# A change to a kernel

A Trainium2 kernel in Tile. Each change is traced through the code before it is run; then its result is given, and at the end why.

## The inputs

From the reference program:

~~~python
D_MODEL = 1024
BATCH = 1
SEQ = 512
DEPTH = 1
GRID_W = 64
CTX_LEN = 256
N_HEADS = 4
D_KEY = D_MODEL // 2
D_VAL = D_MODEL
HEAD_K = D_KEY // N_HEADS
HEAD_V = D_VAL // N_HEADS
DECAY_RANK = 16
DECAY_TAU = 16.0
CHUNK = 64
D_CONV = D_MODEL
CONV_W = 3
D_FF = ((-(-8 * D_MODEL // 3)) + 255) // 256 * 256
EPS = 1e-6
IN_SPLITS = (D_KEY, D_KEY, D_VAL, D_VAL, 2 * DECAY_RANK, D_CONV, D_CONV, D_CONV, D_MODEL, D_MODEL)
N_IN = sum(IN_SPLITS)
kernel_name = "hybrid_gla_shortconv_dit_block"
_drawn_inputs = setup_inputs
def setup_inputs(seed: int = 0) -> dict:
    key = jax.random.key(seed)
    ks = jax.random.split(key, 20)
    nrm = lambda k, shape, s: jax.random.normal(k, shape, jnp.float32) * s
    return {
        "x": nrm(ks[0], (BATCH, SEQ, D_MODEL), 1.0),
        "c": nrm(ks[1], (BATCH, D_MODEL), 1.0),
        "ctx": nrm(ks[2], (BATCH, CTX_LEN, D_MODEL), 1.0),
        "c_ctx": nrm(ks[3], (D_MODEL,), 1.0),
        "w_ada": nrm(ks[4], (DEPTH, D_MODEL, 6 * D_MODEL), 0.5 * D_MODEL ** -0.5),
        "b_ada": nrm(ks[5], (DEPTH, 6 * D_MODEL), 0.01),
        "g_mix": 1.0 + nrm(ks[6], (DEPTH, D_MODEL), 0.02),
        "w_in": nrm(ks[7], (DEPTH, D_MODEL, N_IN), D_MODEL ** -0.5),
        "w_dec_up": nrm(ks[8], (DEPTH, 2, DECAY_RANK, D_KEY), DECAY_RANK ** -0.5),
        "b_dec": nrm(ks[9], (DEPTH, 2, D_KEY), 0.1),
        "g_head": 1.0 + nrm(ks[10], (DEPTH, HEAD_V), 0.02),
        "w_gla_out": nrm(ks[11], (DEPTH, D_VAL, D_MODEL), D_VAL ** -0.5),
        "w_conv": nrm(ks[12], (DEPTH, CONV_W, D_CONV), CONV_W ** -0.5),
        "w_conv_out": nrm(ks[13], (DEPTH, D_CONV, D_MODEL), D_CONV ** -0.5),
        "w_mix_out": nrm(ks[14], (DEPTH, D_MODEL, D_MODEL), D_MODEL ** -0.5),
        "g_ffn": 1.0 + nrm(ks[15], (DEPTH, D_MODEL), 0.02),
        "w_ffn_in": nrm(ks[16], (DEPTH, D_MODEL, 2 * D_FF), D_MODEL ** -0.5),
        "w_ffn_out": nrm(ks[17], (DEPTH, D_FF, D_MODEL), D_FF ** -0.5),
        "g_final": 1.0 + nrm(ks[18], (D_MODEL,), 0.02),
    }
def setup_inputs(seed=0):
    import zlib
    import numpy as np
    out = dict(_drawn_inputs(seed))
    spreads = {}
    factors = {'ctx': 14.554,
     'c_ctx': 22.611,
     'b_ada': 4.45,
     'g_mix': 6.622,
     'w_dec_up': 3.214,
     'b_dec': 64.0,
     'g_head': 176.717,
     'g_ffn': 64.0,
     'g_final': 23.818}
    for name, (base, spread) in spreads.items():
        noise = np.random.default_rng([zlib.crc32(name.encode()), seed]).standard_normal(out[name].shape)
        drawn = base * np.exp(spread * noise) if base else spread * noise
        out[name] = __import__('jax').numpy.asarray(drawn.astype(out[name].dtype))
    for name, factor in factors.items():
        out[name] = (out[name] * factor).astype(out[name].dtype)
    return out
~~~

## The kernel

This version passes the check below. Parts that the changes do not touch are left out, as marked.

~~~python
from contextlib import ExitStack
import concourse.bass as bass
import concourse.tile as tile
from concourse import mybir
from concourse._compat import with_exitstack
from concourse.masks import make_identity
F32 = mybir.dt.float32
F32R = mybir.dt.float32r
BF16 = mybir.dt.bfloat16
U8 = mybir.dt.uint8
AF = mybir.ActivationFunctionType
ALU = mybir.AluOpType
PSUM = bass.MemoryType.PSUM
P = 128
D = 1024
KT = D // P
T = 512
TC = 256
NT = T // P
NC_ = TC // P
H = 4
HV = 256
CH = 64
DFF = 2816
FT = DFF // P
EPS = 1e-6
INV_TAU = 1.0 / 16.0
# ... lines 28 to 34 stand in the diff
                 w_ffn_in, w_ffn_out, g_final, out):
    nc = tc.nc
    x, ctxt, out = x[0], ctxt[0], out[0]
    w_ada, w_in, w_gla_out, w_conv_out, w_mix_out = (w[0] for w in (w_ada, w_in, w_gla_out, w_conv_out, w_mix_out))
    w_ffn_in, w_ffn_out = w_ffn_in[0], w_ffn_out[0]
    cst = ctx.enter_context(tc.tile_pool(name="cst", bufs=1))
    wp = ctx.enter_context(tc.tile_pool(name="wp", bufs=3))
# ... lines 42 to 49 stand in the diff
        return ep.tile(list(shape), dt, tag="ux", name=name, bufs=NX)
    def bank(name, shape=(P, 512)):
        return ps.tile(list(shape), F32, tag="ps", name=name, bufs=3)
    def gbank(name, shape=(P, 512)):
        return ps.tile(list(shape), F32, tag="pg", name=name, bufs=5)
    def f32(ap):
        return ap.bitcast(F32)
    def split(src, hi, lo):
        nc.scalar.copy(hi, src)
        nc.vector.tensor_sub(lo, src, f32(hi))
    def raw_unit(src, name):
        a, b = src.shape[0] // P, src.shape[1]
        r = wp.tile([P, a, b], F32, tag="raw", name=f"r_{name}", bufs=4)
        nc.sync.dma_start(r, src.rearrange("(a p) b -> p a b", p=P))
        return r
    def split_raw(r, name):
        shp = list(r.shape)
        hi = wp.tile(shp, F32R, tag="whi", name=f"h_{name}", bufs=4)
        lo = wp.tile(shp, F32R, tag="wlo", name=f"l_{name}", bufs=4)
        split(r, hi, lo)
        return hi, lo
    class Slab:
        def __init__(self, w, c0, n, name, k0=0, k1=KT):
            per = 1024 // n
            self.u = []
            for k in range(k0, k1, per):
                e = min(k + per, k1)
                hl = split_raw(raw_unit(w[k * P:e * P, c0:c0 + n], f"{name}_{k}"), f"{name}_{k}")
                self.u += [(hl, i) for i in range(e - k)]
            self.k0 = k0
        def at(self, k, cs):
            (hi, lo), i = self.u[k - self.k0]
            return hi[:, i, cs], lo[:, i, cs]
    def mm3(o, a, b, start, stop):
# ... lines 84 to 95 stand in the diff
    zeros = cst.tile([P, T], BF16, name="zeros")
    nc.vector.memset(zeros, 0.0)
    masks = []
    for d in range(2):
        m = u2(f"m{d}")
        s = 1 if d == 0 else -1
        nc.gpsimd.memset(m, 1.0)
        nc.gpsimd.affine_select(out=m[:, :P], in_=m[:, :P], compare_op=ALU.is_ge, fill=0.0, base=0,
                                pattern=[[s, P]], channel_multiplier=-s)
        mk = cst.tile([P, NT, P], U8, name=f"mask{d}")
# ... lines 106 to 182 stand in the diff
        for k in range(KT):
            mm3(o[:, lo:lo + n], slab.at(k, slice(j * P, (j + 1) * P)),
                (rhs[k][0][:, lo:lo + n], rhs[k][1][:, lo:lo + n]), k == 0, k == KT - 1)
        return o
    wdu = cst.tile([P, 512], F32R, name="wdu")
    wraw = u2("wraw")
    whi_ = u2("wdhi", F32R)
    for d in range(2):
        for r in range(4):
            nc.sync.dma_start(wraw[d * 64 + r * 16:d * 64 + r * 16 + 16, :], w_dec_up[0, d])
    nc.vector.tensor_copy(whi_, wraw)
    for d in range(2):
        a = d * 64
        nc.vector.tensor_copy(wdu[a:a + 32, :], f32(whi_)[a:a + 32, :])
        nc.vector.tensor_sub(wdu[a + 32:a + 64, :], wraw[a + 32:a + 64, :], f32(whi_)[a + 32:a + 64, :])
    ddT = cst.tile([P, TC + T], F32R, name="ddT")
    gp = tc.alloc_tile_pool(name="gp", bufs=1)
    og = []
    def g3(name, bufs, dt=F32, tag="g3"):
        return gp.tile([P, TC + T], dt, tag=tag, name=name, bufs=bufs)
    TP = []
    for d in range(2):
        t = gp.tile([P, NT, P], F32, name=f"TP{d}")
        nc.vector.memset(t, 0.0)
        TP.append(t)
    for hd in range(H):
        n = HV + 32 if hd == 0 else HV
        units = []
        per = 1024 // n
        for k in range(0, KT, per):
            e = min(k + per, KT)
            r = wp.tile([P, e - k, n], F32, tag="raw", name=f"r_v{hd}_{k}", bufs=4)
            nc.sync.dma_start(r[:, :, :HV], w_in[k * P:e * P, CV + hd * HV:CV + (hd + 1) * HV].rearrange("(a p) b -> p a b", p=P))
            if hd == 0:
                nc.sync.dma_start(r[:, :, HV:], w_in[k * P:e * P, CD:CD + 32].rearrange("(a p) b -> p a b", p=P))
            hi, lo = split_raw(r, f"v{hd}_{k}")
            units += [(hi[:, i, :], lo[:, i, :]) for i in range(e - k)]
        v = []
        for i in range(NC_ + NT):
            o = bank(f"v{hd}_{i}")
            for k in range(KT):
                a = hc[k] if i < NC_ else h[k]
                j = (i if i < NC_ else i - NC_) * P
                a = (a[0][:, j:j + P], a[1][:, j:j + P])
                mm3(o[:, :n], a, units[k], k == 0, k == KT - 1)
            t = gp.tile([P, HV], F32, tag="v", name=f"v{hd}_{i}", bufs=12)
            nc.scalar.copy(t, o[:, :HV])
            v.append(t)
            if hd == 0:
                st = gp.tile([P, 2, 2, 2, 16], F32, tag="st", name=f"st{i}", bufs=2)
                ddr = o[:, HV:HV + 32].rearrange("p (d r) -> p d r", d=2)
                ddh = gp.tile([P, 2, 16], F32R, tag="ddh", name=f"ddh{i}", bufs=2)
                nc.vector.tensor_copy(ddh, ddr)
                for m in range(2):
                    nc.vector.tensor_copy(st[:, :, m, 0, :], f32(ddh))
                    nc.vector.tensor_sub(st[:, :, m, 1, :], ddr, f32(ddh))
                tp = bank(f"ddt{i}")
                nc.tensor.transpose(tp[:, :P], st.rearrange("p a b c d -> p (a b c d)"), ident)
                nc.vector.tensor_copy(ddT[:, i * P:(i + 1) * P], tp[:, :P])
        r = []
        for q in range(2):
            t = wp.tile([P, 4, 256], F32, tag="raw", name=f"r_kq{hd}_{q}", bufs=4)
            nc.sync.dma_start(t[:, :, 0:P], w_in[q * 512:(q + 1) * 512, CK + hd * P:CK + (hd + 1) * P].rearrange("(a p) b -> p a b", p=P))
            nc.sync.dma_start(t[:, :, P:], w_in[q * 512:(q + 1) * 512, CQ + hd * P:CQ + (hd + 1) * P].rearrange("(a p) b -> p a b", p=P))
            r.append(split_raw(t, f"kq{hd}_{q}"))
        kq = Slab.__new__(Slab)
        kq.u, kq.k0 = [(r[k // 4], k % 4) for k in range(KT)], 0
        kT = g3(f"kT{hd}", 2, tag="kT")
        o = proj(kq, 0, f"kc{hd}", rhs=hc, n=TC)
        nc.scalar.copy(kT[:, :TC], o[:, :TC])
        o = proj(kq, 0, f"kl{hd}")
        nc.scalar.copy(kT[:, TC:], o)
        o = proj(kq, 1, f"q{hd}")
        qT = gp.tile([P, T], F32, tag="qT", name=f"qT{hd}", bufs=2)
        nc.vector.tensor_scalar_mul(qT, o, QSCALE)
        oacc = []
        for i in range(2):
            oacc.append(gbank(f"o{hd}{i}", (P, 2, HV)))
            nc.tensor.matmul(oacc[i].rearrange("p s c -> p (s c)"), zeros[:, :P], zeros, start=True, stop=False)
        t1s, las = [], []
        for d in range(2):
            bd = vec[:, R_BD + d * H + hd:R_BD + d * H + hd + 1]
            nbd = nbdec[:, d * H + hd:d * H + hd + 1]
            t1, la = g3(f"t1_{hd}{d}", 4), g3(f"la_{hd}{d}", 4)
            for (o0, n_) in ((0, TC), (TC, T)):
                z = gbank(f"z{hd}{d}{o0}")
                nc.tensor.matmul(z[:, :n_], wdu[d * 64:(d + 1) * 64, hd * P:(hd + 1) * P], ddT[d * 64:(d + 1) * 64, o0:o0 + n_],
                                 start=True, stop=True)
                nc.scalar.activation(t1[:, o0:o0 + n_], z[:, :n_], AF.Abs, bias=bd)
                nc.scalar.activation(la[:, o0:o0 + n_], z[:, :n_], AF.Relu, bias=nbd, scale=-1.0)
            nc.scalar.activation(t1, t1, AF.Exp, scale=-1.0)
            t1s.append(t1)
            las.append(la)
        for d in range(2):
            nc.scalar.activation(t1s[d], t1s[d], AF.Ln, bias=1.0)
            nc.vector.tensor_add(las[d], las[d], t1s[d])
        for d in range(2):
            la = las[d]
            b = g3(f"b_{hd}{d}", 4)
            if d == 0:
                nc.vector.tensor_tensor_scan(b, smask, la, 0.0, ALU.mult, ALU.add)
                mid, last = CH // 2 - 1, CH - 1
                first_half, second_half = 0, 1
            else:
                nc.vector.tensor_tensor_scan(b[:, ::-1], smask, la[:, ::-1], 0.0, ALU.mult, ALU.add)
# ... lines 288 to 290 left out
            NCH = (TC + T) // CH
            NLC = T // CH
            lat = bc[:, TC // CH:, :]
            X1 = gp.tile([P, NLC, CH], F32, tag="g2", name=f"X1_{hd}{d}", bufs=6)
            nc.vector.tensor_tensor(X1, lat, lat[:, :, mid:mid + 1].broadcast_to([P, NLC, CH]), ALU.subtract)
            k2 = g3(f"k2_{hd}{d}", 4)
            k2c = k2.rearrange("p (n c) -> p n c", c=CH)
            nc.vector.tensor_tensor(k2c, bc, bc[:, :, last:last + 1].broadcast_to([P, NCH, CH]), ALU.subtract)
            q1 = gp.tile([P, T], F32, tag="g2", name=f"q1_{hd}{d}", bufs=6)
            k1 = gp.tile([P, T], F32, tag="g2", name=f"k1_{hd}{d}", bufs=6)
            q2 = gp.tile([P, T], F32, tag="g2", name=f"q2_{hd}{d}", bufs=6)
            X1f = X1.rearrange("p n c -> p (n c)")
            nc.scalar.activation(q1, X1f, AF.Exp, scale=-INV_TAU)
            nc.scalar.activation(k1, X1f, AF.Exp, scale=INV_TAU)
            nc.scalar.activation(q2, b[:, TC:], AF.Exp, scale=-INV_TAU)
            nc.scalar.activation(k2, k2, AF.Exp, scale=INV_TAU)
            ed = sm.tile([P, NCH], F32, tag="ed", name=f"ed{hd}{d}")
            nc.scalar.activation(ed, bc[:, :, last], AF.Exp, scale=-INV_TAU)
            nc.vector.tensor_mul(q1, q1, qT)
            nc.vector.tensor_mul(k1, k1, kT[:, TC:])
            nc.vector.tensor_mul(q2, q2, qT)
            nc.vector.tensor_mul(k2, k2, kT)
            F = gbank(f"F{hd}{d}", (P, NT, P))
            nc.tensor.matmul(F.rearrange("p s c -> p (s c)"), zeros[:, :P], zeros, start=True, stop=True)
            HC = CH // 2
            for s_ in range(NT):
                for c_ in range(2):
                    for hf in range(2):
                        ko = c_ * CH + hf * HC
                        q0, q1_ = (c_ * CH, (c_ + 1) * CH) if hf == first_half else (ko, ko + HC)
                        nc.tensor.matmul(F[ko:ko + HC, s_, q0:q1_], k1[:, s_ * P + ko:s_ * P + ko + HC],
                                         q1[:, s_ * P + q0:s_ * P + q1_], start=True, stop=True)
                ko, qo = first_half * CH, second_half * CH
                nc.tensor.matmul(F[ko:ko + CH, s_, qo:qo + CH], k2[:, TC + s_ * P + ko:TC + s_ * P + ko + CH],
                                 q2[:, s_ * P + qo:s_ * P + qo + CH], start=True, stop=True)
            nc.vector.copy_predicated(TP[d], masks[d], F)
            ed2 = ed.rearrange("p (s a) -> p s a", a=2)
            NS = NCH // 2
            q2p = q2.rearrange("p (s a c) -> p s a c", a=2, c=CH)
            k2p = k2.rearrange("p (s a c) -> p s a c", a=2, c=CH)
            nc.vector.tensor_tensor(q2p[:, :, second_half, :], q2p[:, :, second_half, :],
                                    ed2[:, NC_:, first_half:first_half + 1].broadcast_to([P, NT, CH]), ALU.mult)
            nc.vector.tensor_tensor(k2p[:, :, first_half, :], k2p[:, :, first_half, :],
                                    ed2[:, :, second_half:second_half + 1].broadcast_to([P, NS, CH]), ALU.mult)
            dec = sm.tile([P, NS], F32, tag="dec", name=f"dec{hd}{d}")
            nc.vector.tensor_tensor(dec, ed2[:, :, 0], ed2[:, :, 1], ALU.mult)
            order = list(range(NS)) if d == 0 else [1, 0] + list(range(NS - 1, NC_ - 1, -1))
            S = None
            for idx, s_ in enumerate(order):
                if s_ >= NC_:
                    i = s_ - NC_
                    nc.tensor.matmul(oacc[i // 2][:, i % 2, :], q2[:, i * P:(i + 1) * P], S, start=False, stop=False)
                if idx == NS - 1:
                    break
                tp = gbank(f"kt{hd}{d}{s_}")
                nc.tensor.transpose(tp[:, :P], k2[:, s_ * P:(s_ + 1) * P], ident)
                kt = gp.tile([P, P], F32, tag="kt", name=f"kt{hd}{d}{s_}", bufs=4)
                nc.scalar.copy(kt, tp[:, :P])
                kv = gbank(f"kv{hd}{d}{s_}")
                nc.tensor.matmul(kv[:, :HV], kt, v[s_], start=True, stop=True)
                Sn = gp.tile([P, HV], F32, tag="S", name=f"S{hd}{d}{s_}", bufs=4)
                if S is None:
                    nc.vector.tensor_copy(Sn, kv[:, :HV])
                else:
                    nc.vector.scalar_tensor_tensor(Sn, S, dec[:, s_:s_ + 1], kv[:, :HV], ALU.mult, ALU.add)
                S = Sn
        pf = gp.tile([P, T], F32, tag="g2", name=f"pf{hd}", bufs=6)
        nc.vector.tensor_add(pf, TP[0].rearrange("p s c -> p (s c)"), TP[1].rearrange("p s c -> p (s c)"))
        ss = sm.tile([P, NT], F32, tag="sso", name=f"sso{hd}")
        ops = []
        for s_ in range(NT):
            o = oacc[s_ // 2][:, s_ % 2, :]
            sl = slice(s_ * P, (s_ + 1) * P)
            nc.tensor.matmul(o, pf[:, sl], v[NC_ + s_], start=False, stop=s_ % 2 == 1)
            ops.append(o)
        for s_ in range(NT):
            junk = gp.tile([P, HV], F32, tag="junk", name=f"ju{hd}{s_}")
            nc.scalar.activation(junk, ops[s_], AF.Square, accum_out=ss[:, s_:s_ + 1])
        r = rstd_of(ss, NT, HV, f"o{hd}")
        ot = [gbank(f"ot{hd}{j}") for j in range(2)]
        for s_ in range(NT):
            on = gp.tile([P, HV], F32, tag="on", name=f"on{hd}{s_}", bufs=2)
            nc.scalar.mul(on, ops[s_], r[:, s_:s_ + 1])
            for j in range(2):
                nc.tensor.transpose(ot[j][:, s_ * P:(s_ + 1) * P], on[:, j * P:(j + 1) * P], ident)
        for j in range(2):
            t = u2(f"og{hd}{j}")
            nc.vector.tensor_scalar_mul(t, ot[j], vec[:, R_GH + j:R_GH + j + 1])
            og.append(t)
    for hd in range(H):
        sl_ = Slab(w_in, CG + hd * HV, HV, f"g{hd}")
        for j in range(2):
            o = proj(sl_, j, f"g{hd}_{j}")
            t = u2(f"sg{hd}_{j}")
            nc.scalar.activation(t, o, AF.Silu)
            nc.vector.tensor_mul(og[2 * hd + j], og[2 * hd + j], t)
    mg = []
    for pr in range(KT // 2):
        sl_ = Slab(w_in, CGB + pr * 256, 256, f"gb{pr}")
        for j in range(2):
            o = proj(sl_, j, f"gb{pr}{j}")
            t = u2(f"m{pr}{j}")
            nc.scalar.activation(t, o, AF.Sigmoid)
# ... lines 394 to 432 stand in the diff
            o = proj(sl_, j, f"cc{pr}{j}")
# ... lines 434 to 440 stand in the diff
            ct = 2 * pr + j
            o = proj(sl_, j, f"ch{pr}{j}")
            t = ux(f"u{ct}", F32, (P, ROWS, GW))
            nc.vector.tensor_mul(t, o.rearrange("p (r w) -> p r w", w=GW), ccs[j].rearrange("p (r w) -> p r w", w=GW))
            uc = ux(f"uc{ct}", F32, (P, ROWS, GW))
            w_ = [vec[:, R_WC + i * KT + ct:R_WC + i * KT + ct + 1] for i in range(3)]
            nc.vector.tensor_scalar_mul(uc, t, w_[1])
# ... lines 448 to 454 stand in the diff
            t = ux(f"cbu{pr}{j}")
            nc.vector.tensor_mul(t, o, ucs[j].rearrange("p r w -> p (r w)"))
            hi, lo = ux(f"cuh{pr}{j}", F32R), ux(f"cul{pr}{j}", F32R)
# ... lines 458 to 463 stand in the diff
            nc.vector.tensor_mul(mg[2 * pr + j], o, mg[2 * pr + j])
    oghl = []
    for i, t in enumerate(og):
        hi, lo = ux(f"ogh{i}", F32R), ux(f"ogl{i}", F32R)
        split(t, hi, lo)
# ... lines 469 to 474 stand in the diff
            o = proj(sl_, j, f"ga{pr}{j}")
            t = ux(f"sa{pr}{j}")
            nc.scalar.activation(t, o, AF.Sigmoid)
            sa.append(t)
        sl_ = Slab(w_gla_out, pr * 256, 256, f"go{pr}")
        for j in range(2):
            i = 2 * pr + j
            o = proj(sl_, j, f"yg{pr}{j}", rhs=oghl)
            t = ux(f"yg{pr}{j}")
            nc.vector.tensor_mul(t, o, sa[j])
            nc.vector.tensor_add(t, t, mg[i])
# ... lines 486 to 497 stand in the diff
    for t in range(NT):
        xt = [u2(f"x1_{t}{i}") for i in range(2)]
        for i in range(2):
            nc.sync.dma_start(xt[i], x[t * P:(t + 1) * P, i * 512:(i + 1) * 512])
# ... lines 502 to 576 stand in the diff
def kernel(**inputs):
    import numpy as _np
    import concourse.bacc as _bacc
    import concourse.tile as _tile
    from concourse import mybir as _mybir
    from concourse.bass_utils import run_bass_kernel_spmd as _run
    nc = _bacc.Bacc("TRN2", target_bir_lowering=False, num_devices=1, dynamic_dma_scratch_size=1024)
    arrays, args = {}, []
    for name in _INS:
        a = _np.ascontiguousarray(inputs[name])
        arrays[f"in_{name}_dram"] = a
        args.append(nc.dram_tensor(f"in_{name}_dram", a.shape, _mybir.dt.from_np(a.dtype), kind="ExternalInput").ap())
    for i, (shape, dtype) in enumerate(_OUTS):
        dt = _mybir.dt.from_np(_np.dtype(dtype))
        args.append(nc.dram_tensor(f"out_{i}_dram", shape, dt, kind="ExternalOutput").ap())
    with _tile.TileContext(nc) as tc:
        hybrid_block(tc, *args)
    r = _run(nc, [arrays], core_ids=[0])
    return r.results[0]["out_0_dram"]
~~~

## The check

Each version is built for the chip and then run in the instruction-level simulator with its race detector on. The run must end, and the outputs must be finite and agree with the reference within bounds. A version can fail by a data race, a semaphore race, a deadlock, NaN or inf, wrong values, a read of memory that it has not written, or a refusal by the build. The simulator fills memory that was never written with NaN and refuses most reads of bytes that still belong to an earlier tile. Tile gives a tile its slot at its first write; tiles of one tag take their slots in the order in which the code first writes them, while other ready work may be reordered; a deadlock over slots is found when the kernel is built.

## Change 1, to the kernel above

~~~diff
--- before.py
+++ after.py
@@ -28,7 +28,7 @@
 QSCALE = 128.0 ** -0.5
 CQ, CK, CV, CG, CD = 0, 512, 1024, 2048, 3072
 CCB, CCC, CCH, CGA, CGB = 3104, 4128, 5152, 6176, 7200
-R_C, R_CC, R_GM, R_GF, R_BA, R_GH, R_BD, R_WC, R_N = 0, 8, 16, 24, 32, 80, 82, 90, 114
+R_GM, R_GF, R_BA, R_GH, R_BD, R_WC, R_N = 0, 8, 16, 64, 66, 74, 98
 @with_exitstack
 def hybrid_block(ctx: ExitStack, tc: tile.TileContext, x, c, ctxt, c_ctx, w_ada, b_ada, g_mix, w_in,
                  w_dec_up, b_dec, g_head, w_gla_out, w_conv, w_conv_out, w_mix_out, g_ffn,
@@ -42,8 +42,8 @@
     up = ctx.enter_context(tc.tile_pool(name="up", bufs=1))
     sm = ctx.enter_context(tc.tile_pool(name="sm", bufs=4))
     ps = ctx.enter_context(tc.tile_pool(name="ps", bufs=8, space=PSUM))
-    NU = 34
-    NX = 45
+    NU = 44
+    NX = 35
     def u2(name, dt=F32, shape=(P, 512)):
         return up.tile(list(shape), dt, tag="u2", name=name, bufs=NU)
     def ux(name, dt=F32, shape=(P, 512)):
@@ -84,12 +84,116 @@
         nc.tensor.matmul(o, a[0], b[0], start=start, stop=False)
         nc.tensor.matmul(o, a[0], b[1], start=False, stop=False)
         nc.tensor.matmul(o, a[1], b[0], start=False, stop=stop)
+    def rstd_of(ss, n, width, name):
+        r = sm.tile([P, n], F32, tag=f"rs{n}", name=f"rs_{name}")
+        nc.scalar.activation(r, ss, AF.Sqrt, bias=eps, scale=1.0 / width)
+        nc.vector.reciprocal(r, r)
+        return r
+    c_rows = cst.tile([16, P], F32, name="c_rows")
+    nc.sync.dma_start(c_rows[0:8, :], c.rearrange("o (r f) -> (o r) f", f=P))
+    nc.sync.dma_start(c_rows[8:16, :], c_ctx.rearrange("(r f) -> r f", f=P))
+    w_ada_v = w_ada[:, :2 * D].rearrange("(q a p) (s f) -> q p a s f", q=2, p=P, s=2)
+    def ada_load(f):
+        us = []
+        for q in range(2):
+            u = wp.tile([P, 4, 2, P], F32, tag="raw", name=f"r_wa{f}_{q}", bufs=4)
+            for s_ in range(2):
+                nc.sync.dma_start(u[:, :, s_, :], w_ada_v[q][:, :, s_, f * P:(f + 1) * P])
+            us.append(u)
+        return us
+    wa = {0: ada_load(0)}
     ident = cst.tile([P, P], F32, name="ident")
     make_identity(nc, ident)
+    eps = cst.tile([P, 1], F32, name="eps")
+    nc.vector.memset(eps, EPS)
     ones = cst.tile([P, P], F32, name="ones")
     nc.vector.memset(ones, 1.0)
-    eps = cst.tile([P, 1], F32, name="eps")
-    nc.vector.memset(eps, EPS)
+    cps = bank("cps")
+    nc.tensor.transpose(cps[:, :16], c_rows, ident[:16, :16])
+    c2 = cst.tile([P, 16], F32, name="c2")
+    nc.scalar.activation(c2, cps[:, :16], AF.Silu)
+    c2v = c2.rearrange("p (s k) -> p k s", s=2)
+    vrow = u2("vrow")
+    vec = cst.tile([P, R_N], F32, name="vec")
+    nbdec = cst.tile([P, 2 * H], F32, name="nbdec")
+    def small_vectors():
+        for r0, src in ((R_GM, g_mix), (R_GF, g_ffn), (R_BA, b_ada), (R_GH, g_head)):
+            n = src.shape[1] // P
+            nc.sync.dma_start(vrow[r0:r0 + n, :P], src.rearrange("o (r f) -> (o r) f", f=P))
+        nc.sync.dma_start(vrow[R_BD:R_BD + 8, :P], b_dec[0].rearrange("d (r f) -> (d r) f", f=P))
+        nc.sync.dma_start(vrow[R_WC:R_WC + 24, :P], w_conv[0].rearrange("d (r f) -> (d r) f", f=P))
+        vps = bank("vps")
+        nc.tensor.transpose(vps[:, :R_N], vrow[:R_N, :P], ident[:R_N, :R_N])
+        nc.vector.tensor_copy(vec, vps[:, :R_N])
+        nc.vector.tensor_scalar_mul(nbdec, vec[:, R_BD:R_BD + 2 * H], -1.0)
+    hp = tc.alloc_tile_pool(name="hp", bufs=1)
+    xsT = hp.tile([P, KT, T], F32, name="xsT")
+    xcT = hp.tile([P, KT, TC], F32, name="xcT")
+    def tokens(i):
+        src, dst, j = (x, xsT, i) if i < NT else (ctxt, xcT, i - NT)
+        xt = hp.tile([P, D], F32, tag="xt", name=f"xt{i}", bufs=4)
+        nc.sync.dma_start(xt, src[j * P:(j + 1) * P, :])
+        junk = hp.tile([P, D], F32, tag="jk", name=f"junk{i}", bufs=1)
+        ss = sm.tile([P, 1], F32, tag="ss", name=f"ss{i}")
+        nc.scalar.activation(junk, xt, AF.Square, accum_out=ss)
+        r = rstd_of(ss, 1, D, f"x{i}")
+        nc.vector.tensor_scalar_mul(xt, xt, r)
+        for hh_ in range(2):
+            tp = gbank(f"xtp{i}_{hh_}", (P, 4, P))
+            for k in range(4):
+                nc.tensor.transpose(tp[:, k, :], xt[:, (hh_ * 4 + k) * P:(hh_ * 4 + k + 1) * P], ident)
+            if hh_ == 0:
+                nc.scalar.copy(dst[:, :4, j * P:(j + 1) * P], tp)
+            else:
+                nc.vector.tensor_copy(dst[:, 4:, j * P:(j + 1) * P], tp)
+    modT = cst.tile([P, KT, 2, 2], F32, name="modT")
+    gs = cst.tile([P, KT, 2], F32, name="gs")
+    rows = {}
+    def ada_rows(f):
+        rows[f] = gbank(f"ada{f}")
+        for q in range(2):
+            for k in range(4):
+                nc.tensor.matmul(rows[f][0:2, :256], c2v[:, q * 4 + k, :], wa[f][q][:, k].rearrange("p s f -> p (s f)"),
+                                 start=(q + k == 0), stop=(q == 1 and k == 3))
+    h, hc = [], []
+    def modulate(f):
+        rsb = sm.tile([2, 256], F32, tag="adar", name=f"adar{f}", bufs=2)
+        nc.vector.tensor_copy(rsb, rows[f][0:2, :256])
+        cp = gbank(f"adac{f}")
+        for s_ in range(2):
+            nc.tensor.transpose(cp[:, 2 * s_:2 * s_ + 2], rsb[:, s_ * P:(s_ + 1) * P], ident[0:2, 0:2])
+        nc.vector.tensor_tensor(modT[:, f], cp[:, 0:4].rearrange("p (s c) -> p s c", s=2),
+                                vec[:, R_BA + f:R_BA + f + KT + 1:KT].unsqueeze(2).broadcast_to([P, 2, 2]), ALU.add)
+        nc.vector.scalar_tensor_tensor(gs[:, f, :], modT[:, f, 1, :], 1.0,
+                                       vec[:, R_GM + f:R_GM + f + 1].broadcast_to([P, 2]), ALU.add, ALU.mult)
+        for src, dst, j in ((xcT, hc, 1), (xsT, h, 0)):
+            if j:
+                t = u2(f"hc{f}", F32R, (P, 2, TC))
+                hi, lo = t[:, 0, :], t[:, 1, :]
+            else:
+                hi, lo = u2(f"hh{f}", F32R), u2(f"hl{f}", F32R)
+            g_, sh = gs[:, f, j:j + 1], modT[:, f, 0, j:j + 1]
+            nc.scalar.activation(hi, src[:, f, :], AF.Identity, scale=g_, bias=sh)
+            nc.vector.tensor_scalar(src[:, f, :], src[:, f, :], g_, sh, ALU.mult, ALU.add)
+            nc.vector.tensor_sub(lo, src[:, f, :], f32(hi))
+            dst.append((hi, lo))
+    tokens(0)
+    wa[1] = ada_load(1)
+    ada_rows(0)
+    for i in range(1, NT):
+        tokens(i)
+    ada_rows(1)
+    small_vectors()
+    for f in range(2, KT):
+        wa[f] = ada_load(f)
+        if f == 2:
+            for i in range(NC_):
+                tokens(NT + i)
+        ada_rows(f)
+        modulate(f - 2)
+    modulate(KT - 2)
+    modulate(KT - 1)
+    hp.release()
     smask = cst.tile([P, TC + T], BF16, name="smask")
     nc.vector.memset(smask, 1.0)
     nc.vector.memset(smask.rearrange("p (n c) -> p n c", c=CH)[:, :, 0:1], 0.0)
@@ -106,77 +210,6 @@
         for s_ in range(NT):
             nc.vector.tensor_copy(mk[:, s_, :], m[:, :P])
         masks.append(mk)
-    vrow = u2("vrow")
-    for r0, src in ((R_C, c), (R_CC, c_ctx.unsqueeze(0)), (R_GM, g_mix), (R_GF, g_ffn), (R_BA, b_ada), (R_GH, g_head)):
-        n = src.shape[1] // P
-        nc.sync.dma_start(vrow[r0:r0 + n, :P], src.rearrange("o (r f) -> (o r) f", f=P))
-    nc.sync.dma_start(vrow[R_BD:R_BD + 8, :P], b_dec[0].rearrange("d (r f) -> (d r) f", f=P))
-    nc.sync.dma_start(vrow[R_WC:R_WC + 24, :P], w_conv[0].rearrange("d (r f) -> (d r) f", f=P))
-    vps = bank("vps")
-    nc.tensor.transpose(vps[:, :R_N], vrow[:R_N, :P], ident[:R_N, :R_N])
-    vec = cst.tile([P, R_N], F32, name="vec")
-    nc.vector.tensor_copy(vec, vps[:, :R_N])
-    nbdec = cst.tile([P, 2 * H], F32, name="nbdec")
-    nc.vector.tensor_scalar_mul(nbdec, vec[:, R_BD:R_BD + 2 * H], -1.0)
-    c2 = cst.tile([P, 16], F32, name="c2")
-    nc.scalar.activation(c2, vec[:, R_C:R_C + 16], AF.Silu)
-    c2v = c2.rearrange("p (s k) -> p k s", s=2)
-    def rstd_of(ss, n, width, name):
-        r = sm.tile([P, n], F32, tag=f"rs{n}", name=f"rs_{name}")
-        nc.scalar.activation(r, ss, AF.Sqrt, bias=eps, scale=1.0 / width)
-        nc.vector.reciprocal(r, r)
-        return r
-    hp = tc.alloc_tile_pool(name="hp", bufs=1)
-    xsT = hp.tile([P, KT, T], F32, name="xsT")
-    xcT = hp.tile([P, KT, TC], F32, name="xcT")
-    for i in range(NT + NC_):
-        src, dst, j = (x, xsT, i) if i < NT else (ctxt, xcT, i - NT)
-        xt = raw_unit(src[j * P:(j + 1) * P, :], f"x{i}")[:, 0, :]
-        junk = wp.tile([P, D], F32, tag="whi", name=f"junk{i}", bufs=4)
-        ss = sm.tile([P, 1], F32, tag="ss", name=f"ss{i}")
-        nc.scalar.activation(junk, xt, AF.Square, accum_out=ss)
-        r = rstd_of(ss, 1, D, f"x{i}")
-        xs = wp.tile([P, D], F32, tag="wlo", name=f"xs{i}", bufs=4)
-        nc.vector.tensor_scalar_mul(xs, xt, r)
-        for hh_ in range(2):
-            tp = gbank(f"xtp{i}_{hh_}", (P, 4, P))
-            for k in range(4):
-                nc.tensor.transpose(tp[:, k, :], xs[:, (hh_ * 4 + k) * P:(hh_ * 4 + k + 1) * P], ident)
-            nc.any.tensor_copy(dst[:, hh_ * 4:hh_ * 4 + 4, j * P:(j + 1) * P], tp)
-    modT = cst.tile([P, 16, 2], F32, name="modT")
-    for s_ in range(8):
-        row = gbank(f"ada{s_}")
-        for q in range(2):
-            r = raw_unit(w_ada[q * 512:(q + 1) * 512, s_ * 256:(s_ + 1) * 256], f"wa{s_}_{q}")
-            for k in range(4):
-                nc.tensor.matmul(row[0:2, :256], c2v[:, q * 4 + k, :], r[:, k, :],
-                                 start=(q + k == 0), stop=(q == 1 and k == 3))
-        rsb = sm.tile([2, 256], F32, tag="adar", name=f"adar{s_}", bufs=2)
-        nc.vector.tensor_copy(rsb, row[0:2, :256])
-        cp = gbank(f"adac{s_}")
-        for k in range(2):
-            nc.tensor.transpose(cp[:, 2 * k:2 * k + 2], rsb[:, k * P:(k + 1) * P], ident[0:2, 0:2])
-        nc.vector.tensor_tensor(modT[:, 2 * s_:2 * s_ + 2, :], cp[:, 0:4].rearrange("p (f s) -> p f s", s=2),
-                                vec[:, R_BA + 2 * s_:R_BA + 2 * s_ + 2].unsqueeze(2).broadcast_to([P, 2, 2]), ALU.add)
-    gs = cst.tile([P, KT, 2], F32, name="gs")
-    nc.vector.scalar_tensor_tensor(gs, modT[:, KT:2 * KT, :], 1.0,
-                                   vec[:, R_GM:R_GM + KT].unsqueeze(2).broadcast_to([P, KT, 2]), ALU.add, ALU.mult)
-    h, hc = [], []
-    for k in range(KT):
-        tmp = u2(f"ht{k}")
-        nc.vector.tensor_scalar(tmp, xsT[:, k, :], gs[:, k, 0:1], modT[:, k, 0:1], ALU.mult, ALU.add)
-        hi, lo = u2(f"hh{k}", F32R), u2(f"hl{k}", F32R)
-        split(tmp, hi, lo)
-        h.append((hi, lo))
-        if k % 2 == 0:
-            tmp = u2(f"hct{k}", F32, (P, 2, TC))
-            hi, lo = u2(f"hch{k}", F32R, (P, 2, TC)), u2(f"hcl{k}", F32R, (P, 2, TC))
-            for m in range(2):
-                nc.vector.tensor_scalar(tmp[:, m, :], xcT[:, k + m, :], gs[:, k + m, 1:2], modT[:, k + m, 1:2],
-                                        ALU.mult, ALU.add)
-            split(tmp, hi, lo)
-            hc += [(hi[:, m, :], lo[:, m, :]) for m in range(2)]
-    hp.release()
     def proj(slab, j, name, rhs=None, lo=0, n=T, o=None):
         rhs = rhs or h
         o = bank(name) if o is None else o
@@ -394,39 +427,46 @@
             mg.append(t)
     gp.release()
     ep = ctx.enter_context(tc.tile_pool(name="ep", bufs=1))
-    gt1 = [ux(f"gt1{i}") for i in range(2)]
     mod2 = cst.tile([P, 16], F32, name="mod2")
-    for i in range(2):
-        nc.sync.dma_start(gt1[i], b_ada[0, 2 * D + i * 512:2 * D + (i + 1) * 512].partition_broadcast(P))
-    def ada_acc(s_):
-        acc = ux(f"acc{s_}", F32, (P, 256))
-        for q in range(2):
-            r = raw_unit(w_ada[q * 512:(q + 1) * 512, s_ * 256:(s_ + 1) * 256], f"wa{s_}_{q}")
+    gates = {}
+    ada_todo = [(2, q) for q in range(4)] + [(3, q) for q in range(4)] + [(4, q) for q in range(4)] + [(5, q) for q in range(4)]
+    ada_open = []
+    def ada_tick():
+        for m, q, acc in ada_open:
+            o = gbank(f"ad{m}{q}")
+            if m in (2, 5):
+                nc.tensor.matmul(o[:, :256], ones, acc, start=True, stop=True)
+                g_ = gates[m][q // 2][:, (q % 2) * 256:(q % 2 + 1) * 256]
+                nc.vector.tensor_add(g_, g_, o[:, :256])
+            else:
+                for j in range(2):
+                    nc.tensor.matmul(o[:, 2 * j:2 * j + 2], acc[:, j * P:(j + 1) * P], ones[:, 0:2], start=True, stop=True)
+                c_ = (m - 3) * KT + 2 * q
+                nc.vector.tensor_tensor(mod2[:, c_:c_ + 2], o[:, 0:4].rearrange("p (f s) -> p f s", s=2)[:, :, 0],
+                                        vec[:, R_BA + 24 + c_:R_BA + 24 + c_ + 2], ALU.add)
+        ada_open.clear()
+        if not ada_todo:
+            return
+        m, q = ada_todo.pop(0)
+        if m in (2, 5) and q == 0:
+            gates[m] = [u2(f"gt{m}{i}") for i in range(2)]
+            for i in range(2):
+                nc.sync.dma_start(gates[m][i], b_ada[0, m * D + i * 512:m * D + (i + 1) * 512].partition_broadcast(P))
+        acc = u2(f"acc{m}{q}", F32, (P, 256))
+        for z in range(2):
+            c0 = m * D + q * 256
+            w_ = raw_unit(w_ada[z * 512:(z + 1) * 512, c0:c0 + 256], f"wa{m}{q}_{z}")
             for k in range(4):
-                ck = c2[:, q * 4 + k:q * 4 + k + 1]
-                if q + k == 0:
-                    nc.vector.tensor_scalar_mul(acc, r[:, k, :], ck)
+                ck = c2[:, z * 4 + k:z * 4 + k + 1]
+                if z + k == 0:
+                    nc.vector.tensor_scalar_mul(acc, w_[:, k, :], ck)
                 else:
-                    nc.vector.scalar_tensor_tensor(acc, r[:, k, :], ck, acc, ALU.mult, ALU.add)
-        return acc
-    def ada_gate(gt, m, q):
-        acc = ada_acc(m * 4 + q)
-        o = gbank(f"gt{m}{q}")
-        nc.tensor.matmul(o[:, :256], ones, acc, start=True, stop=True)
-        g_ = gt[q // 2][:, (q % 2) * 256:(q % 2 + 1) * 256]
-        nc.vector.tensor_add(g_, g_, o[:, :256])
-    def ada_mod(q):
-        acc = ada_acc(12 + q)
-        o = gbank(f"md{q}")
-        for j in range(2):
-            nc.tensor.matmul(o[:, 2 * j:2 * j + 2], acc[:, j * P:(j + 1) * P], ones[:, 0:2], start=True, stop=True)
-        nc.vector.tensor_tensor(mod2[:, 2 * q:2 * q + 2], o[:, 0:4].rearrange("p (f s) -> p f s", s=2)[:, :, 0],
-                                vec[:, R_BA + 24 + 2 * q:R_BA + 24 + 2 * q + 2], ALU.add)
-    ada_steps = [lambda q=q: ada_gate(gt1, 2, q) for q in range(4)] + [lambda q=q: ada_mod(q) for q in range(8)]
+                    nc.vector.scalar_tensor_tensor(acc, w_[:, k, :], ck, acc, ALU.mult, ALU.add)
+        ada_open.append((m, q, acc))
     ROWS, GW = T // CH, 64
     cu = []
     for pr in range(KT // 2):
-        ada_steps.pop(0)()
+        ada_tick()
         sl_ = Slab(w_in, CCC + pr * 256, 256, f"cc{pr}")
         ccs = []
         for j in range(2):
@@ -434,7 +474,7 @@
             t = ux(f"cc{pr}{j}")
             nc.scalar.copy(t, o)
             ccs.append(t)
-        ada_steps.pop(0)()
+        ada_tick()
         sl_ = Slab(w_in, CCH + pr * 256, 256, f"ch{pr}")
         ucs = []
         for j in range(2):
@@ -448,7 +488,7 @@
             nc.vector.scalar_tensor_tensor(uc[:, :, 1:], t[:, :, :GW - 1], w_[0], uc[:, :, 1:], ALU.mult, ALU.add)
             nc.vector.scalar_tensor_tensor(uc[:, :, :GW - 1], t[:, :, 1:], w_[2], uc[:, :, :GW - 1], ALU.mult, ALU.add)
             ucs.append(uc)
-        ada_steps.pop(0)()
+        ada_tick()
         sl_ = Slab(w_in, CCB + pr * 256, 256, f"cb{pr}")
         for j in range(2):
             o = proj(sl_, j, f"cb{pr}{j}")
@@ -458,6 +498,7 @@
             split(t, hi, lo)
             cu.append((hi, lo))
     for pr in range(KT // 2):
+        ada_tick()
         sl_ = Slab(w_conv_out, pr * 256, 256, f"co{pr}")
         for j in range(2):
             o = proj(sl_, j, f"yc{pr}{j}", rhs=cu)
@@ -469,6 +510,7 @@
         oghl.append((hi, lo))
     me = []
     for pr in range(KT // 2):
+        ada_tick()
         sl_ = Slab(w_in, CGA + pr * 256, 256, f"ga{pr}")
         sa = []
         for j in range(2):
@@ -486,12 +528,6 @@
             hi, lo = ux(f"meh{i}", F32R), ux(f"mel{i}", F32R)
             split(t, hi, lo)
             me.append((hi, lo))
-    gt2 = [u2(f"gt2{i}") for i in range(2)]
-    for i in range(2):
-        nc.sync.dma_start(gt2[i], b_ada[0, 5 * D + i * 512:5 * D + (i + 1) * 512].partition_broadcast(P))
-    ada_steps += [lambda q=q: ada_gate(gt2, 5, q) for q in range(4)]
-    for st_ in ada_steps:
-        st_()
     gs2 = cst.tile([P, KT], F32, name="gs2")
     nc.vector.scalar_tensor_tensor(gs2, mod2[:, KT:], 1.0, vec[:, R_GF:R_GF + KT], ALU.add, ALU.mult)
     x1 = []
@@ -502,75 +538,79 @@
         x1.append(xt)
     sso = cst.tile([P, NT, 2], F32, name="ssm")
     h2 = [(u2(f"h2h{k}", F32R), u2(f"h2l{k}", F32R)) for k in range(KT)]
+    def norm2(t):
+        ss = sm.tile([P, 1], F32, tag="ss", name=f"s2_{t}")
+        nc.vector.tensor_add(ss, sso[:, t, 0:1], sso[:, t, 1:2])
+        r = rstd_of(ss, 1, D, f"f{t}")
+        dg = sm.tile([P, P], F32, tag="dg", name=f"dg{t}", bufs=2)
+        nc.vector.tensor_scalar_mul(dg, ident, r)
+        for q in range(2):
+            tp = gbank(f"x1t{t}{q}", (P, 4, P))
+            for k in range(4):
+                nc.tensor.matmul(tp[:, k, :], x1[t][q][:, k * P:(k + 1) * P], dg, start=True, stop=True)
+            tmp = u2(f"h2t{t}{q}", F32, (P, 4, P))
+            for k in range(4):
+                kk = 4 * q + k
+                g_, sh = gs2[:, kk:kk + 1], mod2[:, kk:kk + 1]
+                hi, lo = (a[:, t * P:(t + 1) * P] for a in h2[kk])
+                nc.scalar.activation(hi, tp[:, k, :], AF.Identity, scale=g_, bias=sh)
+                nc.vector.tensor_scalar(tmp[:, k, :], tp[:, k, :], g_, sh, ALU.mult, ALU.add)
+                nc.vector.tensor_sub(lo, tmp[:, k, :], f32(hi))
     for ch in range(2):
         sl_ = Slab(w_mix_out, ch * 512, 512, f"mx{ch}")
         for t in range(NT):
-            o = gbank(f"mx{ch}{t}")
+            o = bank(f"mx{ch}{t}")
             for k in range(KT):
                 mm3(o, tuple(a[:, t * P:(t + 1) * P] for a in me[k]), sl_.at(k, slice(0, 512)), k == 0, k == KT - 1)
             tmp = u2(f"mt{ch}{t}")
-            nc.vector.tensor_mul(tmp, o, gt1[ch])
+            nc.vector.tensor_mul(tmp, o, gates[2][ch])
             nc.vector.tensor_add(x1[t][ch], x1[t][ch], tmp)
             nc.scalar.activation(tmp, x1[t][ch], AF.Square, accum_out=sso[:, t, ch:ch + 1])
-    for t in range(NT):
-        ss = sm.tile([P, 1], F32, tag="ss", name=f"s2_{t}")
-        nc.vector.tensor_add(ss, sso[:, t, 0:1], sso[:, t, 1:2])
-        r = rstd_of(ss, 1, D, f"f{t}")
-        for q in range(2):
-            xs = u2(f"xs2_{t}{q}")
-            nc.vector.tensor_scalar_mul(xs, x1[t][q], r)
-            tp = gbank(f"x1t{t}{q}", (P, 4, P))
-            for k in range(4):
-                kk = 4 * q + k
-                nc.tensor.transpose(tp[:, k, :], xs[:, k * P:(k + 1) * P], ident)
-            tmp = u2(f"h2t{t}{q}", F32, (P, 4, P))
-            for k in range(4):
-                kk = 4 * q + k
-                nc.vector.tensor_scalar(tmp[:, k, :], tp[:, k, :], gs2[:, kk:kk + 1], mod2[:, kk:kk + 1], ALU.mult, ALU.add)
-                split(tmp[:, k, :], h2[kk][0][:, t * P:(t + 1) * P], h2[kk][1][:, t * P:(t + 1) * P])
+            if ch == 1:
+                norm2(t)
     act = []
     for pr in range(FT // 2):
-        sa_ = Slab(w_ffn_in, pr * 256, 256, f"fa{pr}")
-        sil = []
-        for j in range(2):
-            o = bank(f"fa{pr}{j}")
-            if pr == 0:
-                proj(sa_, j, "", rhs=h2, lo=0, n=256, o=o)
-                proj(sa_, j, "", rhs=h2, lo=256, n=256, o=o)
-            else:
-                proj(sa_, j, "", rhs=h2, o=o)
-            t = u2(f"sil{pr}{j}")
-            nc.scalar.activation(t, o, AF.Silu)
-            sil.append(t)
-        sb_ = Slab(w_ffn_in, DFF + pr * 256, 256, f"fb{pr}")
-        for j in range(2):
-            o = proj(sb_, j, f"fb{pr}{j}", rhs=h2)
-            nc.vector.tensor_mul(sil[j], sil[j], o)
-            hi, lo = ux(f"ah{pr}{j}", F32R), ux(f"al{pr}{j}", F32R)
-            split(sil[j], hi, lo)
+        fa = Slab(w_ffn_in, pr * 256, 256, f"fa{pr}")
+        fb = Slab(w_ffn_in, DFF + pr * 256, 256, f"fb{pr}")
+        todo = [(fa, 0), (fa, 1), (fb, 0), (fb, 1)]
+        if pr == 0:
+            obs = [gbank(f"f{pr}{i}") for i in range(4)]
+            for c0 in (0, 256):
+                for (sl_, j), o in zip(todo, obs):
+                    proj(sl_, j, "", rhs=h2, lo=c0, n=256, o=o)
+        else:
+            obs = [proj(sl_, j, f"f{pr}{i}", rhs=h2) for i, (sl_, j) in enumerate(todo)]
+        for j in range(2):
+            sil = u2(f"sil{pr}{j}")
+            nc.scalar.activation(sil, obs[j], AF.Silu)
+            nc.vector.tensor_mul(sil, sil, obs[2 + j])
+            mk = ux if len(act) < 15 else u2
+            hi, lo = mk(f"ah{pr}{j}", F32R), mk(f"al{pr}{j}", F32R)
+            split(sil, hi, lo)
             act.append((hi, lo))
     gfb = [u2(f"gfb{i}") for i in range(2)]
     for i in range(2):
         nc.sync.dma_start(gfb[i], g_final[i * 512:(i + 1) * 512].partition_broadcast(P))
     sso = cst.tile([P, NT, 2], F32, name="ssf")
+    KL = 16
     for ch in range(2):
         sl_ = Slab(w_ffn_out, ch * 512, 512, f"fo{ch}", 0, FT)
         obs = [(gbank if (t + ch) % 2 else bank)(f"fo{ch}{t}") for t in range(NT)]
-        for k in range(FT):
-            for t in range(NT):
-                mm3(obs[t], tuple(a[:, t * P:(t + 1) * P] for a in act[k]), sl_.at(k, slice(0, 512)), k == 0, k == FT - 1)
+        steps = [(k, t) for k in range(KL) for t in range(NT)] + [(k, t) for t in range(NT) for k in range(KL, FT)]
+        for k, t in steps:
+            mm3(obs[t], tuple(a[:, t * P:(t + 1) * P] for a in act[k]), sl_.at(k, slice(0, 512)), k == 0, k == FT - 1)
         for t in range(NT):
             tmp = u2(f"ft{ch}{t}")
-            nc.vector.tensor_mul(tmp, obs[t], gt2[ch])
+            nc.vector.tensor_mul(tmp, obs[t], gates[5][ch])
             nc.vector.tensor_add(x1[t][ch], x1[t][ch], tmp)
             nc.scalar.activation(tmp, x1[t][ch], AF.Square, accum_out=sso[:, t, ch:ch + 1])
-    for t in range(NT):
-        ss = sm.tile([P, 1], F32, tag="ss", name=f"sf{t}")
-        nc.vector.tensor_add(ss, sso[:, t, 0:1], sso[:, t, 1:2])
-        r = rstd_of(ss, 1, D, f"fin{t}")
-        for i in range(2):
-            nc.vector.scalar_tensor_tensor(x1[t][i], x1[t][i], r, gfb[i], ALU.mult, ALU.mult)
-            nc.sync.dma_start(out[t * P:(t + 1) * P, i * 512:(i + 1) * 512], x1[t][i])
+            if ch == 1:
+                ss = sm.tile([P, 1], F32, tag="ss", name=f"sf{t}")
+                nc.vector.tensor_add(ss, sso[:, t, 0:1], sso[:, t, 1:2])
+                r = rstd_of(ss, 1, D, f"fin{t}")
+                for i in range(2):
+                    nc.vector.scalar_tensor_tensor(x1[t][i], x1[t][i], r, gfb[i], ALU.mult, ALU.mult)
+                    nc.sync.dma_start(out[t * P:(t + 1) * P, i * 512:(i + 1) * 512], x1[t][i])
 _INS = ["x", "c", "ctx", "c_ctx", "w_ada", "b_ada", "g_mix", "w_in", "w_dec_up", "b_dec", "g_head", "w_gla_out",
         "w_conv", "w_conv_out", "w_mix_out", "g_ffn", "w_ffn_in", "w_ffn_out", "g_final"]
 _OUTS = [((1, 512, 1024), "float32")]
~~~

### Trace

1. Hunks in order.
 - `R_*` offsets repacked, `R_N` 114 to 98; `NU` 34 to 44, `NX` 45 to 35.
 - Prologue rewritten: `c_rows`, `cps`, `c2`, `ada_load` (tag raw), `tokens` (pool hp, tags xt and jk), `ada_rows` and `modulate` (tag pg, `modT` reshaped, `gs` per f), `small_vectors`; the old blocks go.
 - Ada steps become `ada_tick`; gates and `acc` move from ux to u2; ticks are added in the conv-out and gate loops.
 - Mix loop: `norm2(t)` inside it, scaling by a `dg` matmul; `mx` moves to tag ps.
 - FFN: four products per `pr`; `act` split between ux and u2.
 - FFN out: step order changed; final norm moved inside the `ch` loop.

2. Are all rows of `vrow[:R_N]` written before the transpose? g_mix fills 0–7, g_ffn 8–15, b_ada (48 rows) 16–63, g_head 64–65, b_dec 66–73, w_conv 74–97. That is 98 rows, none missing. `c_rows` gets rows 0–7 from c and 8–15 from c_ctx, so `c2` columns 0–7 are c and 8–15 c_ctx, which `c2v` and `c2[:, z * 4 + k]` expect. `small_vectors()` runs before the first `modulate`, and `vec` has no earlier reader.

3. Does the new ada column order match? `w_ada_v` splits 2048 columns into s=2, f=1024. For f=0 the unit holds columns 0–127 (shift) and 1024–1151 (scale), and `wa[f][q][:, k]` is [P,2,128], flattened to 256. Row block q, a, p equals (q*4+a)*128+p, matching `c2v[:, q * 4 + k, :]`. The two transposes fill `cp[:, 0:2]` and `cp[:, 2:4]`, read as s, c. The bias slice for f=7 is `vec[:, 23:32:8]`, columns 23 and 31: the right two. `gs` takes `modT[:, f, 1, :]`, the scale. `modulate` is called 0..5 in the loop, then 6 and 7, so `h` and `hc` are appended in k order.

4. Can `modulate` read a value already overwritten? `activation(hi, src[:, f, :], ...)` on ScalarE reads, then VectorE rewrites `src[:, f, :]` in place, then `tensor_sub(lo, src, f32(hi))`. Tile tracks the write after read and the later reads. The VectorE value and ScalarE's fused one may differ by a rounding, but `lo` is taken against the stored `hi`, so hi+lo still follows the VectorE value. `hc` halves are 256 columns each in one 2048-byte tile.

5. Do the pg banks (5 slots) cycle in the prologue? First writes run xtp0 twice, ada0, six xtp, ada1, four xtp, ada2, adac0, ada3, adac1. Held rows peak at f-2, f-1, f, plus one adac: four. While ada0 and ada1 are held, xtp has three slots. The raw tag holds wa0 and wa1 (four tiles); wa2 waits only on `ada_rows(0)`, which precedes it. This closes.

6. Space, in bytes per partition, at the ep phase.
 - cst: zeros 1024, ident 512, ones 512, smask 1536, masks 1024, vec 416, wdu 2048, ddT 3072, c_rows 512, the rest 480: 11136.
 - sm: six small tags 896, adar 2048, dg 1024: 3968.
 - wp 49152; up 44 × 2048 = 90112; ep 35 × 2048 = 71680.
 - Sum 226048. Active SBUF is 229376 in the Trainium skill's SBUF page; `dynamic_dma_scratch_size=1024` leaves 228352 if that is the whole reserve. The margin is 2304. The old sum, about 224576, already exceeded the 208 KiB figure of the default scratch, so the small scratch does set the limit.
 - The gp phase is about 60 KiB instead of 70 for ep, and hp 44 KiB, both lower.

7. Does ux at 35 jam? Conv phase: `cu` 16 plus a few temporaries. At `ogh`: cu 16 + 16 = 32. In the gate loop at pr=3: oghl 16, me 12, sa 2, yg 1, then meh and mel, 33. At the second j, 16 + 14 + 2 + 1 + 2 = 35, and by then the last oghl reader, `proj(... rhs=oghl)`, precedes that yg, so freeing depends only on earlier work. FFN puts 15 pairs, 30 tiles, in ux after `me` is done.

8. Does u2 at 44 jam? Ep phase: h 16, og 8, mg 8, gates 4, acc 2 is 38. x1 brings 8 more, waiting at worst on `og`, whose readers are earlier. FFN end: x1 8, h2 16, gates[5] 2, act pairs 15–21 are 14, total 40, with `sil` rotating in the rest; gfb makes 42 and h2 frees before `ft`. No tile waits on its own successor.

9. Ticks: 12 in the conv loop, 4 in conv-out, 4 in the gate loop, 20 in all. Sixteen pops; the 17th finishes (5,3), the rest return. m=3 writes `mod2` 0–7, m=4 writes 8–15, with bias `R_BA + 24 + c_`. `gs2` and `gates[2]` are read after that. Each `acc` is read in the following tick, when finished.

10. norm2: `x1` slice as lhsT with `dg` gives out[f, t] = x1[t, f]·r[t], the scaled transpose. Four single matmuls with `start=True` share a bank; the Trainium skill's PSUM page says `first_mm` clears bits over the bank, not data, so finished columns stand. ScalarE and VectorE both read `tp`; Tile serializes these two engines' accesses to its bank. Both halves of `sso[:, t]` are written before `norm2(t)` in ch 1.

11. FFN for pr ≥ 1: four `proj` banks are written before any reader in the code, and tag ps has three slots. Is that a cycle? The fourth write waits for obs[0], whose last reader is `activation(sil, obs[j], AF.Silu)`. That needs only obs[0] and a u2 slot, on ScalarE, which holds nothing awaiting obs[3]; ready work of another tag may go ahead. The wait is met. At pr=0, four of five pg banks are used; fa and fb take 2 + 2 of the four whi slots. The halves of a bank are consecutive finished groups.

12. FFN out: 11 units, 4 slots. Up to k=15 k is outer, so units free in order. Then k 16–21 with t outer needs units 8, 9, 10 together: three of four. Every obs[t] starts at k=0 and stops at k=21. `x1` in ch 1 is final before its squared sum and the store.

13. Weighing: no value, order or slot fault was followed to a failure. The riskiest new access is the fourth ps bank in the FFN, closed by the Silu that needs only the first bank; next is the 2304-byte margin. A pass is the forecast.

Verdict before the run: it passes the check (chance of passing: 83 in 100).

### Result

The version passed the check.

## Why change 1 passed

A near version read memory that it had not written, or went out of bounds:

~~~text
RuntimeError: Attempt to read data for sbuf tensor xcT_99 (id: 17) accessed memory that's partially uninitialized
~~~

From that version to this one:

~~~diff
--- before.py
+++ after.py
@@ -187,6 +187,7 @@
     for f in range(2, KT):
         wa[f] = ada_load(f)
-        if f < 2 + NC_:
-            tokens(NT + f - 2)
+        if f == 2:
+            for i in range(NC_):
+                tokens(NT + i)
         ada_rows(f)
         modulate(f - 2)
~~~

The place most easily broken is the context half of `modulate(0)`. It reads `src[:, f, :]` of `xcT`, all 256 columns of one f. Each `tokens(NT + i)` fills only 128 of them: `dst[:, :4, j * P:(j + 1) * P]` and its partner write columns 0–127 for i = 0 and 128–255 for i = 1. `NC_` is 2, so both calls must stand before the first `modulate`.

They do. In the trip f = 2, `for i in range(NC_): tokens(NT + i)` makes both calls, and `modulate(f - 2)`, that is `modulate(0)`, follows. `xsT` is complete earlier, through `tokens(0)` and `for i in range(1, NT)`.

The near version spread the calls with `if f < 2 + NC_: tokens(NT + f - 2)`. Trip 2 wrote columns 0–127 and then called `modulate(0)`; columns 128–255 came only in trip 3. The message says a read of `xcT` met partially uninitialized memory, which fits exactly. The reader is likely `nc.scalar.activation(hi, src[:, f, :], ...)`, the first in code order; the message does not name it.

The rule comes from the code and the message: Tile orders a read after the writes that precede it in the code, and a later write after the read, so in code unrolled by Python loops, as here, a write traced later cannot feed it. What the near version would do on a chip is not run.

The trace in hindsight. No step checked who writes `xcT` before `modulate(0)`, the place where the near version failed. Step 5 lists "four xtp" ahead of `ada2` and `adac0`, which contains the needed order, but uses it only to count banks. The pass was therefore forecast without closing this risk.

Step 1 is false in "gates and `acc` move from ux to u2": only `gt1` and `acc` moved, since `gt2` was already made by `u2`. The space total in step 6 recounts to 226048 and the tick count in step 9 to 20.

The result settles, for build and simulator, the doubts of step 13: the fourth ps bank in the FFN and the 2304-byte margin, whose limit assumed the small scratch was the whole reserve.

To carry over. When a change interleaves producers that each fill a slice of a tile with a consumer that reads the whole free width, run the loop's first trip by hand and check that every slice is written in the code before that first read.
